# A change to a kernel

A Trainium2 kernel in Tile. Each change is traced through the code before it is run; then its result is given, and at the end why.

## The inputs

From the reference program:

~~~python
D_MODEL = 2048
BATCH = 1
SEQ = 256
DEPTH = 1
MEM_LEN = 256
RMS_EPS = 1e-6
DN_HEAD_DIM = 128
DN_WIDTH = D_MODEL // 2
DN_HEADS = DN_WIDTH // DN_HEAD_DIM
DN_CONV = 4
DN_CHUNK = 64
RW_HEAD_DIM = 64
RW_WIDTH = D_MODEL - DN_WIDTH
RW_HEADS = RW_WIDTH // RW_HEAD_DIM
RW_DECAY_LORA = 64
RW_AAA_LORA = 64
RW_GATE_LORA = 128
RW_GN_EPS = 64e-5
DN_COLS = 4 * DN_WIDTH + 2 * DN_HEADS
RW_COLS = 3 * RW_WIDTH + RW_DECAY_LORA + RW_AAA_LORA + RW_GATE_LORA
IN_COLS = DN_COLS + RW_COLS
XA_HEADS = 4
XA_HEAD_DIM = 128
XA_WIDTH = XA_HEADS * XA_HEAD_DIM
FFN_HIDDEN = 4 * D_MODEL
GROUP_WIDTH = 128
HEAD_DIM = 128
D_GMLP = D_MODEL // 4
D_SB = D_MODEL // 4
D_MIX = D_GMLP + D_SB
N_GMLP_GROUPS = D_GMLP // GROUP_WIDTH
N_SB_HEADS = D_SB // HEAD_DIM
N_MIX_GROUPS = D_MIX // GROUP_WIDTH
D_IN = 2 * D_GMLP + 3 * D_SB
SPLIT_POINTS = (D_GMLP, 2 * D_GMLP, 2 * D_GMLP + D_SB, 2 * D_GMLP + 2 * D_SB)
CHUNK = 128
Q_BLOCK = 128
N_GROUPS = 4
EXPERTS_PER_GROUP = 8
TOP_K = 2
def setup_inputs(seed=0):
    out = dict(first_inputs(seed))
    for name, value in second_inputs(seed + 1).items():
        if name != "x":
            out[name + "_2"] = value
    return out
def setup_inputs(seed=0):
    import zlib
    import numpy as np
    out = dict(_drawn_inputs(seed))
    spreads = {}
    factors = {'dn_norm_w': 4.649,
     'rw_w2': 8.0,
     'rw_a2': 3.218,
     'rw_k_k': 5.137,
     'rw_k_a': 4.595,
     'rw_ln_w': 5.496,
     'rw_ln_b': 6.326,
     'xa_norm_w': 8.0,
     'mem_norm_w': 8.0,
     'ffn_norm_w': 2.835,
     'norm1_g_2': 6.053,
     'gm_norm_g_2': 8.0,
     'gm_bs_2': 4.02,
     'q_norm_g_2': 8.0,
     'k_norm_g_2': 8.0,
     'out_norm_g_2': 5.765,
     'norm2_g_2': 4.299,
     'b_group_2': 8.0,
     'b_route_2': 8.0}
    for name, (base, spread) in spreads.items():
        noise = np.random.default_rng([zlib.crc32(name.encode()), seed]).standard_normal(out[name].shape)
        drawn = base * np.exp(spread * noise) if base else spread * noise
        out[name] = jnp.asarray(drawn.astype(out[name].dtype))
    for name, factor in factors.items():
        out[name] = (out[name] * factor).astype(out[name].dtype)
    return out
~~~

## The kernel

This version passes the check below. Parts that the changes do not touch are left out, as marked.

~~~python
from contextlib import ExitStack
import numpy as np
import concourse.bacc as bacc
import concourse.bass as bass
import concourse.tile as tile
from concourse import bass_utils, mybir
from concourse._compat import with_exitstack
F32 = mybir.dt.float32
F32R = mybir.dt.float32r
I32 = mybir.dt.int32
U32 = mybir.dt.uint32
AF = mybir.ActivationFunctionType
# ... lines 13 to 20 left out
def _units(w, cols=512, kc=4):
# ... lines 22 to 66 left out
    same = half[:, None] == half[None, :]
# ... lines 68 to 93 left out
    add("ebase", row(np.tile([64, 128, 192], 32)))
    CST["second"] = (first, off - first)
    return np.ascontiguousarray(np.concatenate(parts, axis=1))
def pack(i):
# ... lines 98 to 104 left out
    dn = lambda t, h: w[:, t * 1024 + h * 128: t * 1024 + h * 128 + 128]
# ... lines 106 to 109 left out
    cols = []
# ... lines 111 to 133 left out
    gu = np.concatenate([f("w_gate_2")[0], f("w_up_2")[0]], axis=2)
# ... lines 135 to 141 left out
class Prog:
    def __init__(self, ctx, tc, ins, out, dumps=None):
        self.ctx, self.tc, self.nc, self.ins, self.out = ctx, tc, tc.nc, ins, out
        self.dumps = dumps or {}
    def pool(self, name, bufs=1, space=None):
        kw = {"space": space} if space else {}
        return self.ctx.enter_context(self.tc.tile_pool(name=name, bufs=bufs, **kw))
    def c(self, name):
        if name in ("st", "inc"):
            return self.c("scm")[:, 128:192] if name == "st" else self.c("scm")[:, 192:256]
        o, n = CST[name]
        first = CST["second"][0]
        return self.cst2[:, o - first:o - first + n] if o >= first else self.cst[:, o:o + n]
# ... lines 155 to 157 left out
    def dump(self, name, ap):
        if name in self.dumps:
            self.nc.sync.dma_start(self.dumps[name], ap)
# ... lines 161 to 163 left out
        self.rawp = self.pool("raw", 3)
# ... lines 165 to 176 left out
        self.mxp = ctx.enter_context(self.tc.tile_pool(name="mx", bufs=1, space=PSUM))
        self.mxbufs = tags
        self.mxtag = next(iter(tags))
    def mx(self, tag=None):
        tag = tag or self.mxtag
        return self.mxp.tile([128, 512], F32, tag=tag, name="mx", bufs=self.mxbufs[tag])
    def acc(self):
        return self.accp.tile([128, 1024], F32, tag="acc", name="acc")
    def mm(self, out, lhsT, rhs, start=True, stop=True):
        return self.nc.tensor.matmul(out, lhsT=lhsT, rhs=rhs, start=start, stop=stop, skip_group_check=True)
# ... lines 187 to 195 left out
        for _ in range(3):
# ... lines 197 to 204 left out
    def wsplit(self, src, ncol):
        nc = self.nc
        nk = src.shape[1]
        r = self.rawp.tile([128, 2048], F32, tag="raw", name="raw")
        nc.sync.dma_start(r[:, :nk * ncol], src.rearrange("p a c -> p (a c)"))
        kper = 1024 // ncol if 1024 % ncol == 0 else 2
        for j in range(0, nk, kper):
# ... lines 212 to 214 left out
            rs = r[:, j * ncol:j * ncol + n]
# ... lines 216 to 219 left out
    def gemm_To(self, srcs, uh, ul, outs, widths):
        ncol = sum(widths)
        kg = srcs[0].shape[1]
        nk = kg * len(srcs)
        offs = [sum(widths[:j]) for j in range(len(widths))]
        for g, src in enumerate(srcs):
# ... lines 226 to 242 left out
        for g, src in enumerate(srcs):
# ... lines 244 to 261 left out
        for tb in range(2):
# ... lines 263 to 314 left out
        ps = self.mx()
# ... lines 316 to 334 left out
    def rw_small(self, acc):
        nc = self.nc
        P = self.rwp
        raw = P.tile([128, 3, 257], F32, tag="praw", name="praw", bufs=2)
# ... lines 339 to 368 left out
        self.bias = b
    def rw_unit(self, u, praw, oT):
        nc = self.nc
        P = self.rwp
# ... lines 373 to 384 left out
        ps = self.mx()
# ... lines 386 to 395 left out
        nc.scalar.activation(pi, cs, AF.Exp, bias=self.bias[:, 0:1], scale=EXPM05)
        px, pw = pwx[:, :, 0:64], pwx[:, :, 1:65]
        pc = pwx[:, :, 64:65]
        ps = self.mx()
# ... lines 400 to 405 left out
        kk = t1()
        nc.scalar.activation(kk, k, AF.Copy, scale=pc_("k_k"))
        sq = t1()
        nc.scalar.activation(sq, kk, AF.Square)
        ps = self.mx()
# ... lines 411 to 422 left out
        rk = t1()
        nc.vector.scalar_tensor_tensor(rk, r, self.rwc[:, 2, u:u + 1], k2, ALU.mult, ALU.mult)
        ps = self.mx()
# ... lines 426 to 429 left out
        for nm, src, sc in (("vt", v, 1.0), ("ktt", kt, 1.0), ("btt", bb, -1.0)):
# ... lines 431 to 490 left out
        ps = self.mx()
# ... lines 492 to 494 left out
        ps = self.mx()
        self.mm(ps[:, 0:256], self.c("hones"), sq)
        rs = t2()
        nc.scalar.activation(rs, ps[:, 0:256], AF.Ln, bias=self.bias[:, 1:2], scale=1.0 / 64.0)
        nc.scalar.activation(rs, rs, AF.Exp, scale=-0.5)
# ... lines 500 to 502 left out
        ps = self.mx()
        self.mm(ps[:, 0:256], lora[:, 1], self.sg)
        nc.vector.tensor_tensor(oT[:, 8 + u], y, ps[:, 0:256], ALU.mult)
    def dn_gates(self, acc):
        nc = self.nc
        P = self.dnp
        gT = P.tile([16, 256], F32, tag="sqq", name="gT", bufs=1)
        nc.scalar.copy(gT, acc[0:16, 0:256])
        ps = self.mx()
        for tb in range(2):
# ... lines 513 to 516 left out
        G = lambda tag: P.tile([128, 2, 8], F32, tag=tag, name=tag, bufs=1)
# ... lines 518 to 520 left out
        nc.scalar.activation(e, ax, AF.Exp, scale=-1.0)
        nc.scalar.activation(e, e, AF.Ln, bias=self.bias[:, 2:3])
# ... lines 523 to 530 left out
        ps = self.mx()
# ... lines 532 to 570 left out
    def dn_head(self, h, kq, vz, oT):
        nc = self.nc
        P = self.dnp
# ... lines 574 to 590 left out
        nc.scalar.activation(s2, yy, AF.Tanh, scale=0.5)
        nc.vector.scalar_tensor_tensor(s2, s2, 1.0, yy, ALU.add, ALU.mult)
        ps = self.mx()
        for j, src in ((0, 0), (1, 2)):
# ... lines 595 to 600 left out
        for tb in range(2):
# ... lines 602 to 605 left out
        for tb in range(2):
            self.mm(psq[:, tb:tb + 1], sq[:, tb * 128:tb * 128 + 128], self.ones[:, 0:1], start=(tb == 0))
        S = lambda tag: self.smp.tile([128, 2], F32, tag=tag, name=tag)
        xk, ik, rk2, sv, sn, skd = S("xk"), S("ik"), S("rk2"), S("sv"), S("sn"), S("skd")
        nc.vector.tensor_scalar(xk, kss, 4e-6, None, ALU.add)
        rk = self.rsqrt(xk, 2, "d")
# ... lines 612 to 619 left out
        for tb in range(2):
            nc.scalar.activation(vt[:, tb], p4[:, 1, tb], AF.Copy, scale=sv[:, tb:tb + 1])
            nc.vector.tensor_scalar(kd[:, tb], p4[:, 0, tb], skd[:, tb:tb + 1], None, ALU.mult)
        ps = self.mx()
# ... lines 624 to 628 left out
        at = P.tile([128, 2, 64], F32, tag="dat", name="dat")
        for tb in range(2):
# ... lines 631 to 636 left out
        for n in range(4):
# ... lines 638 to 640 left out
            if n:
# ... lines 642 to 647 left out
                nc.scalar.activation(t1[tr_], ps[tr_, 128:256], AF.Copy, scale=self.egc[tr_, tb, h:h + 1])
# ... lines 649 to 658 left out
            if n < 3:
                p2 = self.mx()
                self.mm(p2[:, 0:128], kd[tr_, tb], vn[tr_])
                ns = P.tile([128, 128], F32, tag="dst", name="dst")
                if n:
                    nc.vector.scalar_tensor_tensor(ns, st, self.egl[:, hf, tb, h:h + 1], p2[:, 0:128], ALU.mult, ALU.add)
                else:
                    nc.vector.tensor_copy(ns, p2[:, 0:128])
# ... lines 667 to 669 left out
        for tb in range(2):
            nc.scalar.activation(jk[:, tb], ot[:, tb], AF.Square, accum_out=oss[:, tb:tb + 1])
        fx = S("fx")
        nc.vector.scalar_tensor_tensor(fx, oss, 1.0 / 128.0, qs, ALU.mult, ALU.add)
        fr = self.rsqrt(fx, 2, "e")
        ps = self.mx()
        for tb in range(2):
            nc.scalar.activation(ot[:, tb], ot[:, tb], AF.Copy, scale=fr[:, tb:tb + 1])
            self.tr(ps[:, tb * 128:tb * 128 + 128], ot[:, tb])
        nc.vector.scalar_tensor_tensor(oT[:, h], ps[:, 0:256], self.dnw, zz, ALU.mult, ALU.mult)
    def load_rows(self):
        nc = self.nc
        self.dnrow = self.cp.tile([128, 16], F32, name="dnrow")
        nc.sync.dma_start(self.dnrow, self.ins["dnrow"].partition_broadcast(128).rearrange("p a c -> p (a c)"))
        self.dnw = self.cp.tile([128, 1], F32, name="dnw")
        nc.vector.tensor_scalar(self.dnw, self.p("dn_w"), 0.5, None, ALU.mult)
    def norm_T(self, src, w, uh, ul):
        nc = self.nc
        rs = self.rstd(src)
        for tb in range(2):
            for q in range(2):
                s = slice(q * 1024, q * 1024 + 1024)
                if q:
                    nc.scalar.activation(src[:, tb, s], src[:, tb, s], AF.Copy, scale=rs[:, tb:tb + 1])
                else:
                    nc.vector.tensor_scalar(src[:, tb, s], src[:, tb, s], rs[:, tb:tb + 1], None, ALU.mult)
        self.to_T([src[:, tb] for tb in range(2)], w, uh, ul)
    def mod_init(self):
# ... lines 698 to 700 left out
        nc.sync.dma_start(sc[:, 0], self.ins["c"])
        nc.scalar.activation(sc[:, 1], sc[:, 0], AF.Tanh, scale=0.5)
# ... lines 703 to 705 left out
    def mod_half(self, j):
# ... lines 707 to 709 left out
        nc.sync.dma_start(a[0:2], self.ins["bmod"][j])
        for k in range(16):
            w = self.modp.tile([128, 1024], F32, tag="mraw", name="mraw")
            nc.sync.dma_start(w, self.ins["wmod"][j, k])
            nc.vector.scalar_tensor_tensor(a, w, self.silc[:, k:k + 1], a, ALU.mult, ALU.add)
        for g in range(2):
# ... lines 716 to 719 left out
            nc.vector.tensor_reduce(self.modc[:, j // 2, o:o + 4], ps.rearrange("p (c x) -> p c x", c=4),
                                    mybir.AxisListType.X, ALU.add)
    def row_bcast(self, col, dst):
        nc = self.nc
        for g in range(4):
            ps = self.mx()
            for c in range(4):
                k = g * 4 + c
                self.mm(ps[:, c * 128:c * 128 + 128], col[:, k:k + 1].to_broadcast([128, 128]), self.ident, start=(c == 0))
            nc.vector.tensor_copy(dst[:, g * 512:g * 512 + 512], ps)
    def phase1(self):
        self.bp = self.pool("b16", 3)
        with ExitStack() as ctx:
            self.psum(ctx, 0, {"acc": 2, "rwa": 2, "rwb": 2, "dn": 2})
            self.smp = ctx.enter_context(self.tc.tile_pool(name="small1", bufs=3))
            self.rwp = ctx.enter_context(self.tc.tile_pool(name="rwp", bufs=1))
            self.dnp = ctx.enter_context(self.tc.tile_pool(name="dnp", bufs=2))
            return self.mixers()
    def mixers(self):
        nc = self.nc
        b16 = self.b16
        xt = b16()
        for tb in range(2):
            for q in range(2):
                nc.sync.dma_start(xt[:, tb, q * 1024:q * 1024 + 1024], self.ins["x"][tb * 128:tb * 128 + 128, q * 1024:q * 1024 + 1024])
# ... lines 745 to 747 left out
        uh, ul = r16(b16(F32R)), r16(b16(F32R))
        self.norm_T(xt, lambda c: self.p("mix_w", c), uh, ul)
        oT = r16(b16())
        acc, acg = self.mx("acc"), self.mx("dn")
        self.gemm_To([self.ins["win_s"][g] for g in range(4)], uh, ul, [acc[:, 0:256], acc[:, 256:512], acg[:16, 0:256]],
                     (128, 128, 16))
        self.mxtag = "dn"
        self.rw_small(acc)
        self.dn_gates(acg)
        rw, cur = [], None
        gemm = lambda q: self.gemm_T2([self.ins["win"][q, g] for g in range(2)], uh, ul)
        for u in range(8):
            while len(rw) < 3 * u + 3:
                acc = gemm(len(rw) // 2)
                for b in range(2):
# ... lines 763 to 765 left out
                    nc.scalar.copy(praw[:, len(rw) % 3, 1:257], acc[:, b * 256:b * 256 + 256])
                    rw.append(praw)
# ... lines 768 to 771 left out
    def b16(self, dt=F32):
        return self.bp.tile([128, 2, D], dt, tag="b16", name="b16")
    def cols(self, q):
        return slice(q * 512, q * 512 + 512)
    def final_piece(self, q):
        nc = self.nc
        for tb in range(2):
            hs = self.h[:, tb, self.cols(q)]
            nc.scalar.activation(self.mx(), hs, AF.Square, accum_out=self.ss1[:, tb, q:q + 1])
            nc.vector.tensor_tensor(hs, hs, self.wf[:, self.cols(q)], ALU.mult)
            nc.scalar.activation(self.mx(), hs, AF.Square, accum_out=self.ss2[:, tb, q:q + 1])
    def final_init(self):
        self.wf = self.row_slot()
        self.nc.sync.dma_start(self.wf, self.ins["wf"].partition_broadcast(128).rearrange("p a c -> p (a c)"))
        self.ss1 = self.smp.tile([128, 2, 4], F32, tag="ss1", name="ss1", bufs=1)
        self.ss2 = self.smp.tile([128, 2, 4], F32, tag="ss2", name="ss2", bufs=1)
    def add_h(self, acc, q, scale=None):
        nc = self.nc
        for tb in range(2):
            hs = self.h[:, tb, self.cols(q)]
            if scale is None:
                nc.vector.tensor_tensor(hs, acc[:, tb * 512:tb * 512 + 512], hs, ALU.add)
            else:
                nc.vector.scalar_tensor_tensor(hs, acc[:, tb * 512:tb * 512 + 512], scale[:, tb:tb + 1], hs, ALU.mult, ALU.add)
    def mem_kv(self):
# ... lines 797 to 804 left out
        for tb in range(2):
            t = self.rawp.tile([128, 2048], F32, tag="raw", name="raw")
            nc.sync.dma_start(t, self.ins["mem"][tb * 128:tb * 128 + 128])
            mt.append(t)
            self.sumsq(t, ss[:, tb])
        rs = self.rstd_from(ss)
        for tb in range(2):
            nc.scalar.activation(mt[tb], mt[tb], AF.Copy, scale=rs[:, tb:tb + 1])
        mh, ml = r16(self.b16(F32R)), r16(self.b16(F32R))
        self.to_T(mt, lambda c: self.p("mem_w", c), mh, ml)
        for j in range(2):
            acc = self.gemm_T2([self.ins["wk"][j, g] for g in range(2)], mh, ml)
            nc.scalar.copy(self.kT[:, 2 * j:2 * j + 2], acc.rearrange("p (h t) -> p h t", h=2))
        accs = [self.mx(), self.mx()]
        self.gemm_No([self.ins["wv"][g] for g in range(4)], mh, ml, accs)
        for tb in range(2):
            nc.scalar.copy(self.vm[:, tb], accs[tb])
    def xattn(self):
        nc = self.nc
        r16 = lambda a: a.rearrange("p b (k t) -> p (b k) t", t=256)
        with ExitStack() as ctx:
            P = ctx.enter_context(self.tc.tile_pool(name="xa", bufs=2))
            uh, ul = r16(self.b16(F32R)), r16(self.b16(F32R))
            self.to_T([self.h[:, 0], self.h[:, 1]], lambda c: self.p("xa_w", c), uh, ul)
            rs = self.rstd(self.h)
            sc = self.smp.tile([128, 2], F32, tag="xsc", name="xsc")
            nc.vector.tensor_scalar(sc, rs, 128.0 ** -0.5, None, ALU.mult)
            nsc = self.smp.tile([128, 2], F32, tag="xnsc", name="xnsc")
            nc.vector.tensor_scalar(nsc, sc, -1.0, None, ALU.mult)
            acc = self.gemm_T([self.ins["wq"][g] for g in range(4)], uh, ul)
            qT = P.tile([128, 4, 256], F32, tag="qT", name="qT", bufs=1)
            nc.scalar.copy(qT, acc.rearrange("p (h t) -> p h t", h=4))
            xh = P.tile([128, 4, 256], F32R, tag="xh", name="xh", bufs=1)
            xl = P.tile([128, 4, 256], F32R, tag="xl", name="xl", bufs=1)
            for h in range(4):
# ... lines 840 to 842 left out
                S = lambda tag: self.smp.tile([128, 2], F32, tag=tag, name=tag)
                mxv, nb, sm, ri = S("xmx"), S("xnb"), S("xsm"), S("xri")
                nc.vector.tensor_reduce(mxv, ps.rearrange("p (b m) -> p b m", b=2), mybir.AxisListType.X, ALU.max)
                nc.vector.tensor_tensor(nb, mxv, nsc, ALU.mult)
                pr = P.tile([128, 2, 256], F32, tag="pr", name="pr")
                for tb in range(2):
                    nc.scalar.activation(pr[:, tb], ps[:, tb * 256:tb * 256 + 256], AF.Exp, bias=nb[:, tb:tb + 1],
                                         scale=sc[:, tb:tb + 1], accum_out=sm[:, tb:tb + 1])
                nc.vector.reciprocal(ri, sm)
                for tb in range(2):
                    nc.vector.tensor_scalar(pr[:, tb], pr[:, tb], ri[:, tb:tb + 1], None, ALU.mult)
                ps = self.mx()
                for mb in range(2):
                    for tb in range(2):
                        self.tr(ps[:, mb * 256 + tb * 128:mb * 256 + tb * 128 + 128], pr[:, tb, mb * 128:mb * 128 + 128])
# ... lines 858 to 862 left out
                self.hilo(ps[:, 0:256], xh[:, h], xl[:, h])
            for q in range(4):
                acc = self.gemm_N([self.ins["wo"][q, 0]], xh, xl)
                self.add_h(acc, q)
    def ffn(self, extra):
        nc = self.nc
        r16 = lambda a: a.rearrange("p b (k t) -> p (b k) t", t=256)
        with ExitStack() as ctx:
            P = ctx.enter_context(self.tc.tile_pool(name="ffn", bufs=2))
            uh, ul = r16(self.b16(F32R)), r16(self.b16(F32R))
            self.to_T([self.h[:, 0], self.h[:, 1]], lambda c: self.p("ffn_w", c), uh, ul)
            rs = self.rstd(self.h)
            r2 = self.smp.tile([128, 2], F32, tag="r2", name="r2")
            nc.vector.tensor_tensor(r2, rs, rs, ALU.mult)
            def first(g):
                xh = P.tile([128, 8, 256], F32R, tag="fh", name="fh")
                xl = P.tile([128, 8, 256], F32R, tag="fl", name="fl")
                for j in range(2):
                    acc = self.gemm_T([self.ins["w1"][g * 2 + j, k] for k in range(4)], uh, ul)
                    for b in range(2):
# ... lines 883 to 888 left out
                        nc.scalar.copy(xh[:, s], y)
                        nc.vector.tensor_tensor(xl[:, s], y, xh[:, s], ALU.subtract)
                return xh, xl
            def second(g, xh, xl):
                for q in range(4):
                    acc = self.gemm_N([self.ins["w2"][q, g * 2 + k] for k in range(2)], xh, xl)
# ... lines 895 to 898 left out
            cur = first(0)
            for g in range(8):
                nxt = first(g + 1) if g < 7 else None
                for _ in range(2):
                    if extra:
                        extra.pop(0)()
                second(g, *cur)
                cur = nxt
    def later(self):
        self.psum(self.ctx, 2, {"mx": 2, "mg": 1, "lg": 1})
# ... lines 909 to 911 left out
    def phase2(self, oT):
# ... lines 913 to 915 left out
        for tb in range(2):
            nc.sync.dma_start(self.h[:, tb], self.ins["x"][tb * 128:tb * 128 + 128])
        oh, ol = r16(self.b16(F32R)), r16(self.b16(F32R))
        for g in range(8):
            s = slice(g * 2, g * 2 + 2)
            self.hilo(oT[:, s], oh[:, s], ol[:, s])
        for q in range(4):
            acc = self.gemm_N([self.ins["wout"][q, g] for g in range(4)], oh, ol)
            self.add_h(acc, q)
        self.dump("h1", self.h)
        self.xattn()
        self.dump("h2", self.h)
        self.mod_init()
        with ExitStack() as ctx:
            self.modp = ctx.enter_context(self.tc.tile_pool(name="modp", bufs=2))
            self.ffn([lambda j=j: self.mod_half(j) for j in range(12)])
        self.dump("h3", self.h)
        self.dump("modc", self.modc)
    def to_T_ab(self, xn, a, b, uh, ul, pool):
        nc = self.nc
        for c in range(16):
# ... lines 937 to 941 left out
            nc.scalar.copy(uh[:, c, :], f)
            nc.vector.tensor_tensor(ul[:, c, :], f, uh[:, c, :], ALU.subtract)
    def rms_T(self, x, pool):
# ... lines 945 to 948 left out
        for j in range(2):
# ... lines 950 to 952 left out
            nc.scalar.activation(r[:, s], ps, AF.Ln, scale=1.0 / 128.0, bias=self.eps)
        nc.scalar.activation(r, r, AF.Exp, scale=-0.5)
# ... lines 955 to 957 left out
    def ab(self, scale, g, name):
        a = self.smp.tile([128, 16], F32, tag=name, name=name, bufs=1)
        self.nc.vector.scalar_tensor_tensor(a, scale, 1.0, g, ALU.add, ALU.mult)
        return a
    def c2(self):
# ... lines 963 to 966 left out
        nc.sync.dma_start(self.cst2, self.ins["cst"][:, first:first + n])
        self.eps = self.c2p.tile([128, 1], F32, name="eps")
        nc.vector.memset(self.eps, 1e-6)
    def block2(self):
# ... lines 971 to 974 left out
        with ExitStack() as ctx:
            P = ctx.enter_context(self.tc.tile_pool(name="b2", bufs=1))
            gmw = P.tile([128, 4, 128], F32, name="gmw")
            nc.sync.dma_start(gmw, self.ins["gmw"])
            gmb = P.tile([128, 4, 128], F32, name="gmb")
            nc.sync.dma_start(gmb.rearrange("p g t -> p (g t)"), self.ins["gmb"].partition_broadcast(128).rearrange("p a c -> p (a c)"))
            nc.gpsimd.tensor_tensor(gmw, gmw, self.c("le").unsqueeze(1).to_broadcast([128, 4, 128]), ALU.mult)
            X = mybir.AxisListType.X
            rf = self.rstd_from(self.ss1)
            s = self.smp.tile([128, 2], F32, tag="s2", name="s2")
            nc.vector.tensor_reduce(s, self.ss2, X, ALU.add)
# ... lines 986 to 992 left out
            xn = self.b16()
            for q in range(4):
                c = self.cols(q)
                nc.scalar.activation(xn[:, 0, c], h[:, 0, c], AF.Copy, scale=rr[:, 0:1])
                nc.vector.tensor_scalar(xn[:, 1, c], h[:, 1, c], rr[:, 1:2], None, ALU.mult)
            uh, ul = r16(self.b16(F32R)), r16(self.b16(F32R))
            self.to_T_ab(xn, self.ab(self.modc[:, 1], self.p("n1_g"), "A1"), self.modc[:, 0], uh, ul, P)
            for tb in range(2):
                nc.scalar.activation(h[:, tb], h[:, tb], AF.Copy, scale=rf[:, tb:tb + 1])
            self.dump("x2", h)
            g1 = self.row_slot()
            self.row_bcast(self.modc[:, 2], g1)
            w = lambda q: [self.ins["win2"][q, g] for g in range(4)]
# ... lines 1006 to 1015 left out
            def product(j, yh, yl):
                for q in range(4):
                    acc = self.gemm_N([self.ins["wout2"][q, j]], yh, yl)
                    for tb in range(2):
                        t = P.tile([128, 512], F32, tag="xg", name="xg", bufs=2)
                        nc.vector.tensor_tensor(t, acc[:, tb * 512:tb * 512 + 512], g1[:, self.cols(q)], ALU.mult)
                        hs = h[:, tb, self.cols(q)]
# ... lines 1023 to 1029 left out
            for j, (name, gcol) in enumerate((("qn", qs), ("kn", self.p("kg")))):
# ... lines 1031 to 1036 left out
                qk.append(t)
# ... lines 1038 to 1040 left out
            nc.scalar.copy(vb, acc.rearrange("p (b x) -> p b x", b=2))
# ... lines 1042 to 1045 left out
            ltm = self.c("lt").unsqueeze(1).unsqueeze(1).to_broadcast([128, 4, 2, 128])
            dg = lambda a: a.rearrange("p h (c t) -> p h c t", c=3)[:, :, 0:3:2]
            for hd in range(4):
# ... lines 1049 to 1051 left out
                nc.scalar.copy(z[:, hd], ps[:, 0:384])
            nc.vector.scalar_tensor_tensor(fl(e), fl(z), -1.0, fl(z), ALU.mult, ALU.max)
            nc.scalar.activation(fl(e), fl(e), AF.Exp, scale=-1.0)
            nc.scalar.activation(fl(e), fl(e), AF.Ln, bias=self.bias[:, 2:3])
            nc.vector.scalar_tensor_tensor(fl(nl), fl(z), 0.0, fl(e), ALU.max, ALU.add)
            nc.vector.tensor_tensor(dg(nl), dg(nl), ltm, ALU.mult)
            nc.vector.scalar_tensor_tensor(fl(z), fl(z), 0.0, fl(e), ALU.min, ALU.subtract)
            for hd in range(4):
# ... lines 1060 to 1064 left out
                nc.vector.tensor_tensor(z[:, hd], z[:, hd], ps[:, 0:384], ALU.subtract)
            nc.scalar.activation(fl(z), fl(z), AF.Exp)
            nc.vector.tensor_tensor(dg(z), dg(z), ltm, ALU.mult)
            for hd in range(4):
# ... lines 1069 to 1071 left out
                nc.scalar.copy(yb[:, hd], ps[:, 0:256])
            yb = finish(1, yb, ("qn", "kn"))
            self.mxtag = "mg"
# ... lines 1075 to 1085 left out
            nc.vector.tensor_reduce(vs, sq, X, ALU.add)
            nc.vector.tensor_scalar(vs, vs, 1.0 / 128.0, 1e-6, ALU.mult, ALU.add)
            vr = self.rsqrt(vs, 8)
            nc.vector.tensor_tensor(va, va, vr.unsqueeze(2).to_broadcast([128, 8, 128]), ALU.mult)
            for g in range(4):
                ps = self.mx()
                for tb in range(2):
                    self.mm(ps[:, tb * 128:tb * 128 + 128], va[:, tb * 4 + g], gmw[:, g], start=(tb == 0))
                t = P.tile([128, 2, 128], F32, tag="gt", name="gt", bufs=2)
                nc.vector.scalar_tensor_tensor(t, ps[:, 0:256].rearrange("p (b x) -> p b x", b=2), self.p("gng", g),
                                               gmb[:, g].unsqueeze(1).to_broadcast([128, 2, 128]), ALU.mult, ALU.add)
# ... lines 1097 to 1104 stand in the diff
        self.A2 = self.ab(self.modc[:, 4], self.p("n2_g"), "A2")
        self.B2 = self.modc[:, 3]
        wr = R.tile([128, 16, 36], F32, name="wr")
        nc.sync.dma_start(wr, self.ins["wgr"])
        self.wrh = R.tile([128, 16, 36], F32R, name="wrh")
        self.wrl = R.tile([128, 16, 36], F32R, name="wrl")
        self.hilo(wr, self.wrh, self.wrl)
        br = R.tile([128, 36], F32, name="br")
        nc.sync.dma_start(br, self.ins["bgr"].partition_broadcast(128).rearrange("p a c -> p (a c)"))
        ps = self.mx()
        for c in range(16):
            self.mm(ps[:, 0:36], self.B2[:, c:c + 1].to_broadcast([128, 128]), wr[:, c], start=(c == 0), stop=(c == 15))
        self.crow = self.smp.tile([128, 36], F32, tag="crow", name="crow", bufs=1)
        nc.vector.tensor_tensor(self.crow, ps[:, 0:36], br, ALU.add)
        self.ss1 = self.smp.tile([128, 2, 4], F32, tag="ss1", name="ss1", bufs=1)
        self.lg = self.mx("lg")
        self.rp = R
    def route_piece(self, q):
# ... lines 1123 to 1129 stand in the diff
            fl = self.rp.tile([128, 256], F32R, tag="hml", name="hml", bufs=2)
            nc.scalar.activation(fh, ps[:, :256], AF.Copy, scale=self.A2[:, c:c + 1])
            nc.vector.scalar_tensor_tensor(fl, ps[:, :256], self.A2[:, c:c + 1], fh, ALU.mult, ALU.subtract)
            for i, (a, b) in enumerate(((self.wrh, fh), (self.wrh, fl), (self.wrl, fh))):
                self.mm(self.lg[0:36, 0:256], a[:, c], b, start=(c == 0 and i == 0), stop=(c == 15 and i == 2))
        for tb in range(2):
            nc.scalar.activation(self.mx(), h[:, tb, self.cols(q)], AF.Square, accum_out=self.ss1[:, tb, q:q + 1])
        if q == 3:
# ... lines 1138 to 1142 left out
            self.rs = self.rstd_from(self.ss1)
            self.L = self.smp.tile([128, 2, 36], F32, tag="L", name="L", bufs=1)
            for tb in range(2):
                nc.vector.scalar_tensor_tensor(self.L[:, tb], ps[:, tb * 36:tb * 36 + 36], self.rs[:, tb:tb + 1], self.crow,
                                               ALU.mult, ALU.add)
    def route(self, P):
        nc = self.nc
        h = self.h
        X = mybir.AxisListType.X
# ... lines 1152 to 1158 stand in the diff
            G, E = L[:, :, 0:4], L[:, :, 4:36].rearrange("p b (g e) -> p b g e", g=4)
            desc = self.c("desc")
            def first_max(v, n, name):
                m, q, mq, oh = t(name + "m", 2), t(name + "q", 2, n), t(name + "x", 2), t(name + "o", 2, n)
                nc.vector.tensor_reduce(m, v, X, ALU.max)
                nc.vector.tensor_tensor(q, v, e2(m, n), ALU.is_equal)
                nc.vector.tensor_tensor(q, q, b2(desc[:, 8 - n:8], n), ALU.mult)
                nc.vector.tensor_reduce(mq, q, X, ALU.max)
                nc.vector.tensor_tensor(oh, q, e2(mq, n), ALU.is_equal)
                return m, oh
            mg, og = first_max(G, 4, "g")
            pg = t("pg", 2)
            ex = t("ex", 2, 4)
            nc.vector.tensor_tensor(ex, G, e2(mg, 4), ALU.subtract)
            nc.scalar.activation(ex, ex, AF.Exp)
            nc.vector.tensor_reduce(pg, ex, X, ALU.add)
            nc.vector.reciprocal(pg, pg)
            ogb = og.unsqueeze(3).to_broadcast([128, 2, 4, 8])
# ... lines 1177 to 1179 left out
            for tb in range(2):
                nc.vector.tensor_reduce(es[:, tb], em[:, tb].rearrange("p g e -> p e g"), X, ALU.add)
# ... lines 1182 to 1186 left out
            nc.vector.tensor_tensor(w2, m2, m1, ALU.subtract)
# ... lines 1188 to 1197 left out
            S = t("S", 2, 4, 8)
            self.W = P.tile([128, 2, 32], F32, name="W")
            W4 = self.W.rearrange("p b (g e) -> p b g e", g=4)
            gb = lambda a: a.unsqueeze(2).to_broadcast([128, 2, 4, 8])
            nc.vector.tensor_tensor(S, ogb, gb(s8), ALU.mult)
            nc.vector.tensor_tensor(W4, ogb, gb(v8), ALU.mult)
            S2 = S.rearrange("p b g e -> p b (g e)")
            ps = self.mx()
            self.mm(ps[:, 0:64], self.c("lt"), S2.rearrange("p b e -> p (b e)"))
            self.mm(ps[:, 32:64], self.ones, S2[:, 0], start=False)
            for tb in range(2):
                self.mm(ps[:, 64:96], self.ones, S2[:, tb], start=False)
# ... lines 1210 to 1256 stand in the diff
                for tb in range(2):
                    for a in (self.xh, self.xl):
                        self.mm(ps[:, kk * 256:kk * 256 + n], a[:, tb, k * 128:k * 128 + 128], oh[:, tb], start=first)
# ... lines 1260 to 1291 stand in the diff
        nc.vector.scalar_tensor_tensor(th[:n], th[:n], 1.0, ps[:n, 0:256], ALU.add, ALU.mult)
        a = P.tile([128, 256], F32, tag="ea", name="ea", bufs=2)
        nc.vector.scalar_tensor_tensor(a[:n], th[:n], sw[:n], ps[:n, 256:512], ALU.mult, ALU.mult)
        p3 = self.mx()
        for fc in range(2):
# ... lines 1297 to 1316 stand in the diff
                c = (half * 2 + q) * 512
                qs = slice(q * 512, q * 512 + 512)
                y = P.tile([128, 512], F32, tag="ey", name="ey", bufs=2)
                nc.vector.tensor_tensor(y[:n], acc[:n, qs], self.g2row[:n, c:c + 512], ALU.mult)
                nc.scalar.copy(yh[:n, qs], y[:n])
                nc.vector.tensor_tensor(yl[:n, qs], y[:n], yh[:n, qs], ALU.subtract)
                for tb in range(2):
# ... lines 1324 to 1327 left out
                    nc.vector.tensor_tensor(hs, hs, p4, ALU.add)
    def onehot(self, P, quad):
        oh = P.tile([128, 2, 256], F32R, tag="oh", name="oh", bufs=2)
        for tb in range(2):
            self.nc.vector.tensor_tensor(
                oh[:, tb].rearrange("p (e j) -> p e j", j=64),
# ... lines 1334 to 1394 stand in the diff
        self.phase2(oT)
        self.block2()
        self.moe()
        for tb in range(2):
            for q in range(4):
                self.nc.sync.dma_start(self.out[tb * 128:tb * 128 + 128, self.cols(q)], self.h[:, tb, self.cols(q)])
@with_exitstack
def block_pair_kernel(ctx: ExitStack, tc: tile.TileContext, out, ins):
    Prog(ctx, tc, ins, out).run()
def kernel(**inputs):
    arrays = pack(inputs)
    nc = bacc.Bacc("TRN2", target_bir_lowering=False, num_devices=1)
    ins = {k: nc.dram_tensor(k, v.shape, mybir.dt.from_np(v.dtype), kind="ExternalInput").ap() for k, v in arrays.items()}
    out = nc.dram_tensor("out", (T, D), F32, kind="ExternalOutput").ap()
    with tile.TileContext(nc) as tc:
        block_pair_kernel(tc, out, ins)
    r = bass_utils.run_bass_kernel_spmd(nc, [arrays], core_ids=[0])
    return r.results[0]["out"].reshape(1, T, D)
~~~

## The check

Each version is built for the chip and then run in the instruction-level simulator with its race detector on. The run must end, and the outputs must be finite and agree with the reference within bounds. A version can fail by a data race, a semaphore race, a deadlock, NaN or inf, wrong values, a read of memory that it has not written, or a refusal by the build. The simulator fills memory that was never written with NaN and refuses most reads of bytes that still belong to an earlier tile. Tile gives a tile its slot at its first write; tiles of one tag take their slots in the order in which the code first writes them, while other ready work may be reordered; a deadlock over slots is found when the kernel is built. The race detector takes semaphore waits and drains, with what follows from them, as order. Queue order serves between TensorE's matmuls and transposes, except in the row-tile case below; on another engine it does not order a compute instruction's write after an earlier compute instruction's read, whatever the distance. It also counts as data races, when nothing orders them, two engines on one PSUM bank and 32-partition quadrant, reads included; two matmuls from different row tiles of one tiling mode into one bank and quadrant; and two Pool instructions in which different Q7 cores both read or both write the same 16 partitions, the cores being counted from each operand's start partition. A wait on an engine's compute instruction covers its earlier compute instructions. Most reads of SBUF or PSUM bytes last written under another tensor's name are refused, padding included.

## Change 1, to the kernel above

~~~diff
--- before.py
+++ after.py
@@ -1097,8 +1097,11 @@
                 nc.vector.tensor_tensor(ya[:, g], t.rearrange("p b x -> p (b x)"), ua[:, g], ALU.mult)
             self.log_exp_tables()
             ya = finish(0, ya, ("yh", "yl"))
+            self.weights_init()
+            self.load_ahead(2)
             self.route_init(P)
             product(0, *ya)
+            self.load_ahead(5)
             self.dump("x3", h)
     def route_init(self, R):
         nc = self.nc
@@ -1123,7 +1126,7 @@
         nc = self.nc
         h = self.h
         for c in range(4 * q, 4 * q + 4):
-            ps = self.mx()
+            ps = self.mx("mx" if c % 3 else "mg")
             for tb in range(2):
                 self.tr(ps[:, tb * 128:tb * 128 + 128], h[:, tb, c * 128:c * 128 + 128])
             fh = self.rp.tile([128, 256], F32R, tag="hmh", name="hmh", bufs=2)
@@ -1152,7 +1155,6 @@
         with ExitStack() as ctx:
             R = ctx.enter_context(self.tc.tile_pool(name="route", bufs=1))
             t = lambda name, *shape: R.tile([128] + list(shape), F32, tag=name, name=name)
-            xh, xl = self.b16(F32R), self.b16(F32R)
             b2 = lambda a, n: a.unsqueeze(1).to_broadcast([128, 2, n])
             e2 = lambda a, n: a.unsqueeze(2).to_broadcast([128, 2, n])
             L = self.L
@@ -1210,47 +1212,37 @@
             self.rm = P.tile([128, 2, 32], F32, name="rm")
             nc.vector.scalar_tensor_tensor(self.rm, ps[:, 0:64].rearrange("p (b e) -> p b e", b=2), 1.0, S2, ALU.add, ALU.mult)
             nc.vector.tensor_scalar(self.rm, self.rm, -1.0, None, ALU.add)
-            for q in range(4):
-                for tb in range(2):
-                    c = self.cols(q)
-                    nc.scalar.activation(xh[:, tb, c], h[:, tb, c], AF.Copy, scale=self.rs[:, tb:tb + 1])
-                    nc.vector.scalar_tensor_tensor(xl[:, tb, c], h[:, tb, c], self.rs[:, tb:tb + 1], xh[:, tb, c],
-                                                   ALU.mult, ALU.subtract)
-            cnt = t("cnt", 32)
-            nc.vector.tensor_copy(cnt, ps[:, 64:96])
-            has = t("has", 96)
-            nc.vector.tensor_tensor(has.rearrange("p (e b) -> p e b", b=3), cnt.unsqueeze(2).to_broadcast([128, 32, 3]),
-                                    self.c("ethr").unsqueeze(1).to_broadcast([128, 32, 3]), ALU.is_gt)
-            cur = has
-            for k in range(7):
-                d = 1 << k
-                nx = t(f"cum{k % 2}", 96)
-                nc.vector.tensor_copy(nx[:, 0:d], cur[:, 0:d])
-                nc.vector.tensor_tensor(nx[:, d:96], cur[:, d:96], cur[:, 0:96 - d], ALU.add)
-                cur = nx
-            self.nov = P.tile([128, 1], I32, name="nov")
-            nc.vector.tensor_copy(self.nov, cur[:, 95:96])
-            pos = t("pos", 96)
-            nc.vector.tensor_tensor(pos, cur, has, ALU.subtract)
-            hit = t("hit", 8, 96)
-            bx = lambda a: a.unsqueeze(1).to_broadcast([128, 8, 96])
-            nc.vector.tensor_tensor(hit, bx(pos), self.c("iota")[:, 0:8].unsqueeze(2).to_broadcast([128, 8, 96]), ALU.is_equal)
-            nc.vector.tensor_tensor(hit, hit, bx(has), ALU.mult)
-            self.otab = P.tile([128, 2, 8], F32, name="otab")
-            hv = t("hv", 8, 96)
-            for j, nm in enumerate(("eidx", "ebase")):
-                nc.vector.tensor_tensor(hv, hit, bx(self.c(nm)), ALU.mult)
-                nc.vector.tensor_reduce(self.otab[:, j], hv, X, ALU.add)
-            self.ojt = P.tile([128, 1], F32, name="ojt")
-            nc.vector.memset(self.ojt, 0.0)
-        self.xh, self.xl = xh, xl
-        self.dump("W", self.W)
-        self.dump("otab", self.otab)
+            self.cnt = P.tile([128, 32], F32, name="cnt")
+            nc.vector.tensor_copy(self.cnt, ps[:, 64:96])
+    def overflow_table(self, P, S):
+        nc = self.nc
+        t = lambda name: P.tile([128, 96], F32, tag=name, name=name)
+        has = t("has")
+        nc.vector.tensor_tensor(has.rearrange("p (e b) -> p e b", b=3), self.cnt.unsqueeze(2).to_broadcast([128, 32, 3]),
+                                self.c("ethr").unsqueeze(1).to_broadcast([128, 32, 3]), ALU.is_gt)
+        cur = has
+        for k in range(7):
+            d = 1 << k
+            nx = S.tile([128, 96], F32, tag="eth", name="cum", bufs=2)
+            nc.vector.tensor_copy(nx[:, 0:d], cur[:, 0:d])
+            nc.vector.tensor_tensor(nx[:, d:96], cur[:, d:96], cur[:, 0:96 - d], ALU.add)
+            cur = nx
+        pos = t("pos")
+        nc.vector.tensor_tensor(pos, cur, has, ALU.subtract)
+        nm1 = P.tile([128, 1], F32, name="nm1")
+        nc.vector.tensor_scalar(nm1, cur[:, 95:96], -1.0, 0.0, ALU.add, ALU.max)
+        self.nov = P.tile([128, 1], I32, name="nov")
+        nc.vector.tensor_copy(self.nov, nm1)
+        self.ojt = P.tile([128, 1], F32, name="ojt")
+        nc.vector.memset(self.ojt, 0.0)
+        self.ohas, self.opos = has, pos
     def gather(self, P, oh, n):
         nc = self.nc
-        xs = self.b16().rearrange("p b (k t) -> p (b k) t", t=256)
+        out = []
         for j in range(8):
-            ps = self.mx()
+            if j % 2 == 0:
+                out.append(P.tile([128, 4, 256], F32, tag="xs", name="xs", bufs=6))
+            ps = self.mx("mx" if j % 3 else "mg")
             for kk in range(2):
                 k = j * 2 + kk
                 first = kk == 0
@@ -1260,32 +1252,28 @@
                         first = False
             for kk in range(2):
                 k = j * 2 + kk
-                nc.scalar.activation(xs[:, k, 0:n], ps[:, kk * 256:kk * 256 + n], AF.Identity,
+                nc.scalar.activation(out[-1][:, k % 4, 0:n], ps[:, kk * 256:kk * 256 + n], AF.Identity,
                                      scale=self.A2[:, k:k + 1], bias=self.B2[:, k:k + 1])
-        return xs
-    def experts(self, P, srcs, xs, o, oh, wt, ring):
-        nc = self.nc
-        n = 64 * len(srcs)
+        return out
+    def experts(self, P, ne, gu, dn, xs, o, oh, wt):
+        nc = self.nc
+        n = 64 * ne
         ps = self.mx()
         for kg in range(4):
-            ws = []
-            for gu, _ in srcs:
-                w = ring()
-                nc.sync.dma_start(w, gu(kg).rearrange("p a c -> p (a c)"))
-                ws.append(w)
+            ws = gu(kg)
             for kk in range(4):
                 for e, w in enumerate(ws):
-                    self.mm(ps[64 * e:64 * e + 64], xs[:, kg * 4 + kk, o + 64 * e:o + 64 * e + 64], w[:, kk * 512:kk * 512 + 512],
+                    self.mm(ps[64 * e:64 * e + 64], xs[kg][:, kk, o + 64 * e:o + 64 * e + 64], w[:, kk * 512:kk * 512 + 512],
                             start=(kg == 0 and kk == 0), stop=(kg == 3 and kk == 3))
         ot = P.tile([128, 256], F32R, tag="oht", name="oht", bufs=2)
         p2 = self.mx()
         for tb in range(2):
             self.tr(p2[:n, tb * 128:tb * 128 + 128], oh[:, tb].bitcast(F32))
         for tb in range(2):
-            self.mm(p2[:n, 256:256 + len(srcs)], oh[:, tb].bitcast(F32), wt(tb), start=False)
+            self.mm(p2[:n, 256:256 + ne], oh[:, tb].bitcast(F32), wt(tb), start=False)
         nc.scalar.copy(ot[:n], p2[:n, 0:256])
         sw = self.smp.tile([128, 1], F32, tag="slw", name="slw")
-        for e in range(len(srcs)):
+        for e in range(ne):
             nc.vector.tensor_scalar(sw[64 * e:64 * e + 64], p2[64 * e:64 * e + 64, 256 + e:257 + e], 0.5, None, ALU.mult)
         th = P.tile([128, 256], F32, tag="eth", name="eth", bufs=2)
         nc.scalar.activation(th[:n], ps[:n, 0:256], AF.Tanh, scale=0.5)
@@ -1297,20 +1285,15 @@
             self.tr(p3[:, fc * 128:fc * 128 + n], a[:n, fc * 128:fc * 128 + 128])
         at = P.tile([128, 2, 128], F32, tag="eat", name="eat", bufs=2)
         nc.vector.tensor_copy(at[:, :, :n], p3[:, 0:256].rearrange("p (f s) -> p f s", f=2)[:, :, :n])
-        wd = []
-        for fc in range(2):
-            for _, dn in srcs:
-                w = ring()
-                nc.sync.dma_start(w, dn(fc))
-                wd.append(w)
+        wd = dn()
         for half in range(2):
             acc = self.acc()
             for fc in range(2):
                 for q in range(2):
                     c = (half * 2 + q) * 512
-                    for e in range(len(srcs)):
+                    for e in range(ne):
                         self.mm(acc[64 * e:64 * e + 64, q * 512:q * 512 + 512], at[:, fc, 64 * e:64 * e + 64],
-                                wd[fc * len(srcs) + e][:, c:c + 512], start=(fc == 0), stop=(fc == 1))
+                                wd[fc * ne + e][:, c:c + 512], start=(fc == 0), stop=(fc == 1))
             yh = self.hlp.tile([128, 1024], F32R, tag="wh", name="yh")
             yl = self.hlp.tile([128, 1024], F32R, tag="wl", name="yl")
             for q in range(2):
@@ -1334,61 +1317,116 @@
                 self.rm[:, tb, quad * 4:quad * 4 + 4].unsqueeze(2).to_broadcast([128, 4, 64]),
                 self.c("iota").unsqueeze(1).to_broadcast([128, 4, 64]), ALU.is_equal)
         return oh
+    def rows_hilo(self, P):
+        nc = self.nc
+        self.xh, self.xl = self.b16(F32R), self.b16(F32R)
+        for q in range(4):
+            for tb in range(2):
+                c = self.cols(q)
+                f = P.tile([128, 512], F32, tag="ey", name="xf", bufs=2)
+                nc.scalar.activation(f, self.h[:, tb, c], AF.Copy, scale=self.rs[:, tb:tb + 1])
+                nc.scalar.copy(self.xh[:, tb, c], f)
+                nc.gpsimd.tensor_tensor(self.xl[:, tb, c], f, self.xh[:, tb, c], ALU.subtract)
+    def weights_init(self):
+        self.loads = []
+        for p in range(16):
+            for kg in range(4):
+                for e in (2 * p, 2 * p + 1):
+                    self.loads.append(self.ins["wgu"][e, kg].rearrange("p a c -> p (a c)"))
+            for fc in range(2):
+                for e in (2 * p, 2 * p + 1):
+                    self.loads.append(self.ins["wd"][e, fc])
+        self.loaded = []
+        self.slot = self.used = 0
+    def slot_tile(self, P):
+        k = self.slot % 9
+        self.slot += 1
+        if k < 2:
+            if k == 0:
+                self.pair = self.b16()
+            return self.pair[:, k]
+        if k < 5:
+            return self.rawp.tile([128, 2048], F32, tag="raw", name="raw")
+        return P.tile([128, 2048], F32, tag="mw", name="mw", bufs=4)
+    def load_ahead(self, n, P=None):
+        while len(self.loaded) < min(n, len(self.loads)):
+            j = len(self.loaded)
+            if j - 9 + (j % 9 == 0) >= self.used:
+                break
+            w = self.slot_tile(P)
+            self.nc.sync.dma_start(w, self.loads[j])
+            self.loaded.append(w)
+    def take(self, n, P):
+        self.load_ahead(len(self.loads), P)
+        self.used += n
+        return self.loaded[self.used - n:self.used]
     def moe(self):
         nc = self.nc
         with ExitStack() as ctx:
             self.mxtag = "mx"
+            K = ctx.enter_context(self.tc.tile_pool(name="kept", bufs=1))
+            self.route(K)
+            P = ctx.enter_context(self.tc.tile_pool(name="moe", bufs=1))
+            self.load_ahead(9, P)
+            self.rows_hilo(P)
+            oh = self.onehot(P, 0)
+            xs = self.gather(P, oh, 256)
             self.g2row = self.row_slot()
             self.row_bcast(self.modc[:, 5], self.g2row)
-            self.route(ctx.enter_context(self.tc.tile_pool(name="kept", bufs=1)))
-            P = ctx.enter_context(self.tc.tile_pool(name="moe", bufs=1))
-            state = [0]
-            def ring():
-                state[0] += 1
-                if state[0] % 10 < 3:
-                    return self.rawp.tile([128, 2048], F32, tag="raw", name="raw")
-                return P.tile([128, 2048], F32, tag="mw", name="mw", bufs=7)
-            self.overflow(P, ring)
-            src = lambda e: (lambda kg: self.ins["wgu"][e, kg], lambda fc: self.ins["wd"][e, fc])
+            gu = lambda kg: self.take(2, P)
+            dn = lambda: self.take(4, P)
             for quad in range(8):
-                oh = self.onehot(P, quad)
-                xs = self.gather(P, oh, 256)
                 for pr in range(2):
                     p = quad * 2 + pr
-                    self.experts(P, [src(2 * p), src(2 * p + 1)], xs, pr * 128, oh[:, :, pr * 128:pr * 128 + 128],
-                                 lambda tb: self.W[:, tb, 2 * p:2 * p + 2], ring)
-    def overflow(self, P, ring):
+                    if pr and quad < 7:
+                        oh2 = self.onehot(P, quad + 1)
+                        xs2 = self.gather(P, oh2, 256)
+                    self.experts(P, 2, gu, dn, xs, pr * 128, oh[:, :, pr * 128:pr * 128 + 128],
+                                 lambda tb: self.W[:, tb, 2 * p:2 * p + 2])
+                oh, xs = oh2, xs2
+            self.overflow_table(K, P)
+            self.extra(P)
+            n = nc.values_load(self.nov[0:1, 0:1], min_val=0, max_val=7)
+            with self.tc.For_i(0, n, 1):
+                self.extra(P)
+    def extra(self, P):
         nc = self.nc
         X = mybir.AxisListType.X
-        n = nc.values_load(self.nov[0:1, 0:1], min_val=0, max_val=8)
-        with self.tc.For_i(0, n, 1) as i:
-            t = lambda name, *shape: P.tile([128] + list(shape), F32, tag=name, name=name)
-            sel = t("osel", 8)
-            nc.vector.tensor_tensor(sel, self.c("iota")[:, 0:8], self.ojt.to_broadcast([128, 8]), ALU.is_equal)
-            nc.vector.tensor_scalar(self.ojt, self.ojt, 1.0, None, ALU.add)
-            v = t("oval", 2, 8)
-            nc.vector.tensor_tensor(v, self.otab, sel.unsqueeze(1).to_broadcast([128, 2, 8]), ALU.mult)
-            eb = t("oeb", 2)
-            nc.vector.tensor_reduce(eb, v, X, ALU.add)
-            ei = P.tile([128, 1], I32, name="oei")
-            nc.vector.tensor_copy(ei, eb[:, 0:1])
-            oe = t("ooe", 32)
-            nc.vector.tensor_tensor(oe, self.c("iota")[:, 0:32], eb[:, 0:1].to_broadcast([128, 32]), ALU.is_equal)
-            pick = t("opick", 2, 32)
-            oeb = oe.unsqueeze(1).to_broadcast([128, 2, 32])
-            rk, wk = t("ork", 2), t("owk", 2)
-            for a, r in ((self.rm, rk), (self.W, wk)):
-                nc.vector.tensor_tensor(pick, a, oeb, ALU.mult)
-                nc.vector.tensor_reduce(r, pick, X, ALU.add)
-            nc.vector.tensor_tensor(rk, rk, eb[:, 1:2].to_broadcast([128, 2]), ALU.subtract)
-            oh = P.tile([128, 2, 64], F32R, name="ooh")
-            nc.vector.tensor_tensor(oh, self.c("iota").unsqueeze(1).to_broadcast([128, 2, 64]),
-                                    rk.unsqueeze(2).to_broadcast([128, 2, 64]), ALU.is_equal)
-            xs = self.gather(P, oh, 64)
-            e = nc.values_load(ei[0:1, 0:1], engines=(mybir.EngineType.SP,), min_val=0, max_val=31)
-            gu = lambda kg: self.ins["wgu"][bass.ds(e, 1), kg].rearrange("o p a c -> (o p) a c")
-            dn = lambda fc: self.ins["wd"][bass.ds(e, 1), fc].rearrange("o p c -> (o p) c")
-            self.experts(P, [(gu, dn)], xs, 0, oh, lambda tb: wk[:, tb:tb + 1], ring)
+        t = lambda name, *shape: P.tile([128] + list(shape), F32, tag=name, name=name)
+        hit, eb = t("ohit", 96), t("oeb", 2)
+        hv = P.tile([128, 2, 96], F32, tag="eth", name="ohv", bufs=2)
+        live1 = t("olive1", 1)
+        nc.vector.scalar_tensor_tensor(hit, self.opos, self.ojt, self.ohas, ALU.is_equal, ALU.mult)
+        nc.vector.tensor_scalar(self.ojt, self.ojt, 1.0, None, ALU.add)
+        for j, nm in enumerate(("eidx", "ebase")):
+            nc.vector.tensor_tensor(hv[:, j], hit, self.c(nm), ALU.mult)
+        nc.vector.tensor_reduce(eb, hv, X, ALU.add)
+        nc.vector.tensor_reduce(live1, hit, X, ALU.add)
+        ei = P.tile([128, 1], I32, name="oei")
+        nc.vector.tensor_copy(ei, eb[:, 0:1])
+        oe = t("ooe", 32)
+        nc.vector.tensor_tensor(oe, self.c("iota")[:, 0:32], eb[:, 0:1].to_broadcast([128, 32]), ALU.is_equal)
+        pick = t("opick", 2, 32)
+        oeb = oe.unsqueeze(1).to_broadcast([128, 2, 32])
+        rk, wk = t("ork", 2), t("owk", 2)
+        for a, r in ((self.rm, rk), (self.W, wk)):
+            nc.vector.tensor_tensor(pick, a, oeb, ALU.mult)
+            nc.vector.tensor_reduce(r, pick, X, ALU.add)
+        nc.vector.tensor_tensor(rk, rk, eb[:, 1:2].to_broadcast([128, 2]), ALU.subtract)
+        nc.vector.tensor_scalar(rk, rk, 1.0, live1, ALU.add, ALU.mult)
+        nc.vector.tensor_scalar(rk, rk, -1.0, None, ALU.add)
+        oh = P.tile([128, 2, 64], F32R, name="ooh")
+        nc.vector.tensor_tensor(oh, self.c("iota").unsqueeze(1).to_broadcast([128, 2, 64]),
+                                rk.unsqueeze(2).to_broadcast([128, 2, 64]), ALU.is_equal)
+        xs = self.gather(P, oh, 64)
+        e = nc.values_load(ei[0:1, 0:1], engines=(mybir.EngineType.SP,), min_val=0, max_val=31)
+        def load(src):
+            w = self.slot_tile(P)
+            nc.sync.dma_start(w, src)
+            return w
+        gu = lambda kg: [load(self.ins["wgu"][bass.ds(e, 1), kg].rearrange("o p a c -> (o p) (a c)"))]
+        dn = lambda: [load(self.ins["wd"][bass.ds(e, 1), fc].rearrange("o p c -> (o p) c")) for fc in range(2)]
+        self.experts(P, 1, gu, dn, xs, 0, oh, lambda tb: wk[:, tb:tb + 1])
     def run(self):
         self.setup()
         oT = self.phase1()
~~~

### Trace

1. Diff, hunk by hunk:
- block2: `weights_init`, `load_ahead(2)` before `route_init`, `load_ahead(5)` after `product(0)`; tags `b16` and `raw`.
- `route_piece`: `ps` alternates between PSUM tags `mx` and `mg`.
- `route`: the b16 pair `xh, xl` and the overflow table go; `cnt` moves to pool `kept`.
- `overflow_table`: new; builds `has`, `pos`, `nov` and `ojt`, with `cum` under tag `eth`.
- `gather`: writes four tiles [128,4,256], tag `xs`, `bufs=6`, instead of one b16; `ps` alternates tags.
- `experts`: takes weights through `gu(kg)` and `dn()`, indexes `xs[kg]`.
- `rows_hilo`: new; writes `self.xh`, `self.xl` in b16 and uses tag `ey`.
- `weights_init`, `slot_tile`, `load_ahead`, `take`: a nine-slot ring (one b16 as two halves, three `raw`, four `mw`).
- `moe`: the next quad's `gather` is issued before the second pair of the current quad. The overflow body runs once plain, then in a loop.
- `extra`: the overflow body, with `hit` and `live1` computed at run time.

2. Ring arithmetic. The guard is `if j - 9 + (j % 9 == 0) >= self.used: break`. At the first `take(2)`, nine are loaded and used is 0; j=9 gives 1 >= 0, so it breaks, and loads 0,1 are returned. At the second, used is 2: j=9 gives 1, j=10 gives 1, both load; j=11 gives 2 and breaks. The matmuls on loads 0,1 were written before that call, so the b16 pair of load 9 follows its predecessor's last readers. At the first `dn`, used is 8 and loading runs to j=17, so 17 are present and [8:12] exists. There are 16*(8+4)=192 loads; the last take ends at 192. Load order (kg, then e; fc, then e) matches `ws` and `wd[fc * ne + e]`. The ring closes.

3. Early loads without P. `load_ahead(2)` and `load_ahead(5)` pass P=None; j=0..4 uses k<5, which never touches P. Loads 2 to 4 take three `raw` slots after `product(0)` has written its own raw tiles, so they wait on earlier raw readers only. `row_slot` is left out; its earlier uses cannot be judged here.

4. b16 has three slots (`self.pool("b16", 3)`). In `moe` the live ones are the pair, `xh` and `xl`. Pair two waits for pair one's release, which step 2 shows is written first. This count closes at three of three.

5. `rows_hilo`: `f` is written by ScalarE, `xh` is copied by ScalarE, and the subtraction is on Pool from three SBUF operands. Pool touches no PSUM here, so the operands' memory spaces are legal. `self.rs` and `self.h` are written before.

6. `extra`: `hit` combines `opos == ojt` times `ohas`; `ojt` is set by memset in `overflow_table`, called just before. `eb` and `live1` are reduced before use. A dead trip gives rk = (rk+1)*0-1 = -1, which matches no iota value if iota is non-negative, as its use for positions suggests, so nothing is added. `nov` is max(count-1, 0), since one body runs outside the loop. The values close.

7. Space: `mw` goes from 7 to 4 tiles of 8 KiB, freeing 24 KiB; `xs` adds six tiles of 4*256*4 = 4 KiB, also 24 KiB. Other growth is small.

8. The `xs` lifetimes. `gather` does `if j % 2 == 0: out.append(P.tile([128, 4, 256], F32, tag="xs", name="xs", bufs=6))`, so each call first-writes four tiles. For quad 0, four slots are filled before the loop. With pr=0, `experts` reads `xs[kg]` for kg 0..3 at columns 0 to 127. With pr=1, the order is `xs2 = self.gather(P, oh2, 256)` and then `self.experts(P, 2, gu, dn, xs, pr * 128, ...)`, which reads all four old tiles at columns 128 to 255. The question is whether eight tiles are needed with six slots.

9. By count: old tiles hold four slots; `xs2[0]` and `xs2[1]` take the remaining two. `xs2[2]` is first written at j=4 by `nc.scalar.activation(out[-1][:, k % 4, 0:n], ps[...], AF.Identity, ...)`, and needs the slot of old `xs[0]`. That slot is free only after the pr=1 matmuls `xs[kg][:, kk, ...]` at kg=0. Could those matmuls be moved ahead, since they are ready work?

10. Their output is `ps = self.mx()` with `self.mxtag = "mx"`, and `later` gives `{"mx": 2, "mg": 1, "lg": 1}`. The gather's choice `"mx" if j % 3 else "mg"` gives: j=0 mg, 1 mx, 2 mx, 3 mg, 4 mx, 5 mx, 6 mg, 7 mx. The banks of j=0..3 drain into `xs2[0]` and `xs2[1]`. Then j=4 takes one `mx` bank and j=5 the other; both drain only into `xs2[2]`, which has no slot. j=7 wants a third `mx` bank and cannot have one. The pr=1 `ps` carries the same tag, and tiles of one tag are first written in code order, so it stands behind j=7.

11. The circle: the pr=1 `ps` waits for an `mx` bank held by j=4 or j=5; those wait for the activation into `xs2[2]`; it waits for the release of old `xs[0]`; the release waits for the pr=1 matmuls into that `ps`. Reordering does not open it, because both `mx` banks are occupied and order within a tag is fixed. The pr=0 experts cannot help: the old tiles still have their pr=1 readers. It happens already at quad 0, pr=1, whatever the data.

12. Remaining places: `route_piece` on `mg` uses one bank in turn with its readers, which Tile orders. The `extra` gather takes four xs tiles alone, under six. The `oh` tag has two buffers for `oh` and `oh2`, enough.

13. Weighing: the ring, operands and overflow logic hold by the printed lines. The slot circle in `xs` and `mx` is certain on every schedule and is met while the kernel is being built, before any value or race could show. The forecast is a deadlock over slots.

Verdict before the run: it deadlocks (chance of passing: 4 in 100).

### Result

The version deadlocked.

~~~text
DeadlockException: Deadlock detected!
Tile oh_20785 (needed by I-20786, InstTensorTensor from kernel.py::1315) is waiting for a slot of tag 'oh' (without tag= or offset=, a tile's tag is its name) of pool 'moe' (bufs=2); all of that tag's slots are held by oh_20141, oh_20399.
Tile xs_20448 (needed by I-20458, InstActivation from kernel.py::1255) is waiting for a slot of tag 'xs' (without tag= or offset=, a tile's tag is its name) of pool 'moe' (bufs=6); all of that tag's slots are held by xs_20144, xs_20167, xs_20190, xs_20213, xs_20402, xs_20425.
Tile mx_20483 (needed by I-20484, InstMatmult from kernel.py::186) is waiting for a slot of tag 'mx' (without tag= or offset=, a tile's tag is its name) of pool 'mx' (bufs=2); all of that tag's slots are held by mx_20449, mx_20460.
Tile raw_20510 (needed by I-20511, InstDMACopy from kernel.py::1357) is waiting for a slot of tag 'raw' (without tag= or offset=, a tile's tag is its name) of pool 'raw' (bufs=3); all of that tag's slots are held by raw_20283, raw_20293, raw_20500.
Tile mw_20522 (needed by I-20523, InstDMACopy from kernel.py::1357) is waiting for a slot of tag 'mw' (without tag= or offset=, a tile's tag is its name) of pool 'moe' (bufs=4); all of that tag's slots are held by mw_20295, mw_20325, mw_20327, mw_20495.
Tile b16_20566 (needed by I-20567, InstDMACopy from kernel.py::1357) is waiting for a slot of tag 'b16' (without tag= or offset=, a tile's tag is its name) of pool 'b16' (bufs=3); all of that tag's slots are held by b16_20107, b16_20108, b16_20497.
If the tiles on a line above must be live at the same time, raise bufs= for their tag or give some of them another tag.
  line 1447, in kernel: with tile.TileContext(nc) as tc:
~~~

## Trying a fix

Steps 8 to 11 found this fault. The message's `xs_20448` is `xs2[2]`, shut out by six held slots; `mx_20449` and `mx_20460` are the banks of j=4 and j=5, blocking `mx_20483`. The `oh`, `raw`, `mw` and `b16` lines queue behind.

~~~diff
--- before.py
+++ after.py
@@ -1237,8 +1237,8 @@
         nc.vector.memset(self.ojt, 0.0)
         self.ohas, self.opos = has, pos
-    def gather(self, P, oh, n):
+    def gather(self, P, oh, n, js=range(8)):
         nc = self.nc
         out = []
-        for j in range(8):
+        for j in js:
             if j % 2 == 0:
                 out.append(P.tile([128, 4, 256], F32, tag="xs", name="xs", bufs=6))
@@ -1381,7 +1381,9 @@
                     if pr and quad < 7:
                         oh2 = self.onehot(P, quad + 1)
-                        xs2 = self.gather(P, oh2, 256)
+                        xs2 = self.gather(P, oh2, 256, range(4))
                     self.experts(P, 2, gu, dn, xs, pr * 128, oh[:, :, pr * 128:pr * 128 + 128],
                                  lambda tb: self.W[:, tb, 2 * p:2 * p + 2])
+                    if pr and quad < 7:
+                        xs2 = xs2 + self.gather(P, oh2, 256, range(4, 8))
                 oh, xs = oh2, xs2
             self.overflow_table(K, P)
~~~

Four old `xs` tiles and two new ones fill six slots before the second pair. The last two are written after that pair's matmuls in code order, so every slot and bank wait points backwards. No tile is added, so space stays as it was. Half of the early gather remains. The main risk is a race or wrong value that the deadlock hid, for instance around the left-out `row_slot` or the runtime loop. Chance of passing: 77 in 100.

The patched version passed the check.

The pass confirms that the lifetimes of old and new `xs` tiles close with six slots when `range(4, 8)` is gathered after the pair's `experts` call; the patched version was not run on a chip. The patch cures the fault for the check and adds no tile. It gives up half of the early gather: those four chunk pairs no longer come before the second pair's matmuls. The call in `extra` keeps all eight.

## Why change 1 failed

The deciding rule comes from the check's text: tiles of one tag are first written in code order, so a matmul that first writes its PSUM tile cannot pass the first write of an earlier tile of that tag, even where it would free a slot.

Before the change `gather` wrote one `b16` tile, and `moe` called it at the top of each quad, after both `experts` calls of the quad before. Every reader of the old tile then stood ahead of the new tile's first write.

On a chip. The build stops while the instructions are being ordered, so no program exists and nothing reaches a chip.

The trace in hindsight. The trace reached the real cause; steps 8 to 11 decided it, and the recount of j (mg at 0, 3, 6; mx at 1, 2, 4, 5, 7) holds.

Step 12 calls two `oh` buffers enough, and the wait on `oh` in the message does not contradict it: oh_20141 is held only because the stalled experts of pair 1 still have to read it. The patched version passed with that count unchanged.

Step 6 rested on the left-out iota values, and step 3 left the left-out `row_slot` open. The deadlock stopped the build before either could show; the patched version passed the check with both as they were.

To carry over. When a producer call is moved ahead of the last reader of its previous output, count old tiles still to be read plus all new tiles against `bufs`, then follow which PSUM slots the stalled evacuation holds and whether the freeing reader needs the same tag.
